# A change to a kernel

A Trainium2 kernel in Tile. Each change is traced through the code before it is run; then its result is given, and at the end why.

## The inputs

From the reference program:

~~~python
D_MODEL = 1024
BATCH = 1
SEQ = 512
DEPTH = 2
GRID_W = 64
N_MEM = 256
HEAD_DIM = 64
NA_HEADS = 6
NA_KH = 8
NA_KW = 16
DIL_PAIRS = ((128, 1), (512, 4), (2048, 16))
DIL_HEADS_PER_GROUP = 2
DIL_HEADS = 6
MEM_HEADS = 4
D_A = 384
D_B = 384
D_B_OUT = 128
D_M = 256
N_BRANCH = 3
D_IN = 3 * D_A + 3 * D_B + D_M + N_BRANCH * D_MODEL
D_FF = 2816
CONV_W = 3
Q_BLOCK = 128
RMS_EPS = 1e-6
NEG_INF = -1e30
kernel_name = 'hybrid_na_dilated_mem_encoder'
_drawn_inputs = setup_inputs
def setup_inputs(seed: int = 0) -> dict:
    key = jax.random.key(seed)
    ks = jax.random.split(key, 20)
    f32 = jnp.float32
    def nrm(k, shape, scale):
        return jax.random.normal(k, shape, f32) * scale
    def gain(k, shape):
        return 1.0 + 0.05 * jax.random.normal(k, shape, f32)
    return {
        'x': nrm(ks[0], (BATCH, SEQ, D_MODEL), 1.0),
        'mem': nrm(ks[1], (BATCH, N_MEM, D_MODEL), 1.0),
        'mem_norm_g': gain(ks[2], (D_MODEL,)),
        'g_pre_mix': gain(ks[3], (DEPTH, D_MODEL)),
        'w_in': nrm(ks[4], (DEPTH, D_MODEL, D_IN), D_MODEL ** -0.5),
        'rpb_na': nrm(ks[5], (DEPTH, NA_HEADS, 2 * NA_KH - 1, 2 * NA_KW - 1), 0.5),
        'w_mem_kv': nrm(ks[6], (DEPTH, D_MODEL, 2 * D_M), D_MODEL ** -0.5),
        'b_gate': nrm(ks[7], (DEPTH, N_BRANCH, D_MODEL), 0.1),
        'w_br_a': nrm(ks[8], (DEPTH, D_A, D_MODEL), D_A ** -0.5),
        'w_br_b': nrm(ks[9], (DEPTH, D_B_OUT, D_MODEL), D_B_OUT ** -0.5),
        'w_br_m': nrm(ks[10], (DEPTH, D_M, D_MODEL), D_M ** -0.5),
        'w_out': nrm(ks[11], (DEPTH, D_MODEL, D_MODEL), D_MODEL ** -0.5),
        'g_post_mix': gain(ks[12], (DEPTH, D_MODEL)),
        'g_pre_ffn': gain(ks[13], (DEPTH, D_MODEL)),
        'w_up': nrm(ks[14], (DEPTH, D_MODEL, 2 * D_FF), D_MODEL ** -0.5),
        'conv_w': nrm(ks[15], (DEPTH, CONV_W, 2 * D_FF), CONV_W ** -0.5),
        'conv_b': nrm(ks[16], (DEPTH, 2 * D_FF), 0.02),
        'w_down': nrm(ks[17], (DEPTH, D_FF, D_MODEL), D_FF ** -0.5),
        'g_post_ffn': gain(ks[18], (DEPTH, D_MODEL)),
    }
def setup_inputs(seed=0):
    import zlib
    import numpy as np
    out = dict(_drawn_inputs(seed))
    spreads = {}
    factors = {}
    for name, (base, spread) in spreads.items():
        noise = np.random.default_rng([zlib.crc32(name.encode()), seed]).standard_normal(out[name].shape)
        drawn = base * np.exp(spread * noise) if base else spread * noise
        out[name] = __import__('jax').numpy.asarray(drawn.astype(out[name].dtype))
    for name, factor in factors.items():
        out[name] = (out[name] * factor).astype(out[name].dtype)
    return out
~~~

## The kernel

This version passes the check below.

~~~python
import heapq
import concourse.bass as bass
import concourse.tile as tile
from concourse import mybir
from concourse._compat import with_exitstack
F32 = mybir.dt.float32
F32R = mybir.dt.float32r
AF = mybir.ActivationFunctionType
ALU = mybir.AluOpType
AX = mybir.AxisListType
D_MODEL = 1024
SEQ = 512
GRID_W = 64
N_MEM = 256
NA_HEADS = 6
MEM_HEADS = 4
D_FF = 2816
KD = D_MODEL // 128
NIN = 44
NFF = D_FF // 128
RMS_EPS = 1e-6
BIG = 1e30
HALVES = (slice(0, 256), slice(256, 512))
FULL = slice(0, 512)
FIRST = (0, 3, 6, 1, 4, 7)
ORDER = mybir.DependencyInfo(mybir.DependencyClass.NoSync, mybir.DependencyReason.DATA)
V_PRE, V_POST, V_PREF, V_POSTF, V_BG, V_CW, V_CB = 0, 8, 16, 24, 32, 56, 188
V_N = 232
LAT_QK, LAT_SM, LAT_T, LAT_V, LAT_T2 = 1.0, 4.5, 1.5, 2.0, 0.6
STEP_A, STEP_B, STEP_M = 9.0, 9.0, 5.5
SQG, LOG, GEN, KVE = {0: (), 1: ()}, {0: (), 1: ()}, 'GGVGVG', 'VVGG'
SD1 = 4.0
MARGIN = 0.3
SB = True
TAILG = (0, 2, 4, 6)
KVD, GWD, NG, LAT1 = 7.3, 1.0, 2, 12.0
class Woven:
    def __init__(self, tc):
        self.tc, self.nc = tc, tc.nc
        self.clk, self.seq = 0.0, 0
        self.jobs, self.waiting, self.flags = [], [], set()
        self.prev, self.busy = None, False
    def pe(self, inst, cost):
        ins = inst.ins
        if self.prev is not None:
            self.tc.add_manual_dep(ins, self.prev.name, ORDER, reason="issue order")
        self.prev = ins
        self.clk += cost
    def spawn(self, gen, delay=0.0):
        self.seq += 1
        heapq.heappush(self.jobs, (self.clk + delay, self.seq, gen))
    def _step(self):
        due, _, gen = heapq.heappop(self.jobs)
        self.clk = max(self.clk, due)
        self.busy = True
        got = next(gen, None)
        self.busy = False
        if got is None:
            return
        if isinstance(got, str):
            if got in self.flags:
                self.spawn(gen)
            else:
                self.waiting.append((got, gen))
        else:
            self.spawn(gen, got)
    def tick(self):
        while not self.busy and self.jobs and self.jobs[0][0] <= self.clk:
            self._step()
    def give(self, flag):
        self.flags.add(flag)
        for f, gen in [w for w in self.waiting if w[0] == flag]:
            self.spawn(gen)
        self.waiting = [w for w in self.waiting if w[0] != flag]
    def need(self, *flags):
        for f in flags:
            while f not in self.flags:
                self._step()
class Counted:
    def __init__(self, engine, wv, fixed, rate):
        self.engine, self.wv, self.fixed, self.rate, self.t = engine, wv, fixed, rate, 0.0
    def __getattr__(self, name):
        op = getattr(self.engine, name)
        def issue(*args, **kw):
            out = kw["out"] if "out" in kw else args[0]
            n = 1
            for d in out.shape[1:]:
                n *= d
            self.t = max(self.t, self.wv.clk) + self.fixed + n * self.rate
            return op(*args, **kw)
        return issue
@with_exitstack
def tile_hybrid_encoder(ctx, tc, xT, memT, memg, vecs, rpb, w_in, w_kv, w_bra, w_brb, w_brm,
                        w_out, w_up, w_down, c_ident, c_mask, c_tab0, c_tab1, out):
    nc = tc.nc
    depth = w_in.shape[0]
    const = ctx.enter_context(tc.tile_pool(name="const", bufs=1))
    wp = ctx.enter_context(tc.tile_pool(name="wp", bufs=3))
    mp = ctx.enter_context(tc.tile_pool(name="mp", bufs=32))
    hp = ctx.enter_context(tc.tile_pool(name="hp", bufs=16))
    tp = ctx.enter_context(tc.tile_pool(name="tp", bufs=2))
    sp = ctx.enter_context(tc.tile_pool(name="sp", bufs=12))
    ps_mm = ctx.enter_context(tc.tile_pool(name="ps_mm", bufs=3, space=bass.MemoryType.PSUM))
    ps_s = ctx.enter_context(tc.tile_pool(name="ps_s", bufs=2, space=bass.MemoryType.PSUM))
    ps_t = ctx.enter_context(tc.tile_pool(name="ps_t", bufs=2, space=bass.MemoryType.PSUM))
    ps_o = ctx.enter_context(tc.tile_pool(name="ps_o", bufs=1, space=bass.MemoryType.PSUM))
    uid, last_copy, last_act, crit, last_lo = [0], [None], [None], [None], {}
    wv = Woven(tc)
    def nm(s):
        uid[0] += 1
        return f"{s}_{uid[0]}"
    def big(dt=F32R, shape=(128, 512)):
        return mp.tile(list(shape), dt, tag="m", name=nm("m"))
    def htile(dt=F32R, shape=(128, 512)):
        return hp.tile(list(shape), dt, tag="h", name=nm("h"))
    def ktile(dt=F32R, shape=(128, 512)):
        return tp.tile(list(shape), dt, tag="ka", name=nm("ka"), bufs=12)
    def ytile(shape=(128, 512)):
        return tp.tile(list(shape), F32, tag="y", name=nm("y"), bufs=8)
    def small(tag, bufs, shape=(128, 256)):
        return tp.tile(list(shape), F32, tag=tag, name=nm(tag), bufs=bufs)
    def smalls(n=2):
        return sp.tile([128, n], F32, tag="st", name=nm("st"))
    def mmbank(shape=(128, 512)):
        return ps_mm.tile(list(shape), F32, tag="mm", name=nm("mm"))
    def sbank(shape=(128, 512)):
        return ps_s.tile(list(shape), F32, tag="s", name=nm("s"))
    def tbank(shape=(128, 512)):
        return ps_t.tile(list(shape), F32, tag="pt", name=nm("pt"))
    def obank(p=64):
        return ps_o.tile([p, 512], F32, tag="o", name=nm("o"))
    def f32(ap):
        return ap.bitcast(F32)
    G = nc.gpsimd
    ACT, V = Counted(nc.scalar, wv, 0.1, 0.8e-3), Counted(nc.vector, wv, 0.065, 1.05e-3)
    DUP, MDUP = G, G
    MSQ = G
    def ready(least):
        return max(least, max(ACT.t, V.t) - wv.clk + MARGIN)
    xs = [const.tile([128, 4, 512], F32, name=f"x{i}") for i in range(2)]
    x = [xs[k // 4][:, k % 4, :] for k in range(KD)]
    def load_x(half):
        for k in range(0, KD, 2):
            nc.sync.dma_start(out=xs[k // 4][:, k % 4:k % 4 + 2, half], in_=xT[:, k:k + 2, half])
    load_x(HALVES[0])
    eps = const.tile([128, 1], F32, name="eps")
    nc.gpsimd.memset(eps, RMS_EPS)
    ACT.activation(smalls(1), eps, AF.Sqrt)
    mean = const.tile([128, 1], F32, name="mean")
    nc.gpsimd.memset(mean, 1.0 / D_MODEL)
    zero = const.tile([128, 8], F32, name="zero")
    nc.gpsimd.memset(zero, 0.0)
    ident = const.tile([128, 128], F32, name="ident")
    nc.gpsimd.dma_start(out=ident, in_=c_ident)
    vec = const.tile([128, depth, V_N], F32, name="vec")
    nc.gpsimd.dma_start(out=vec, in_=vecs)
    mg = const.tile([128, KD], F32, name="mg")
    nc.gpsimd.dma_start(out=mg, in_=memg)
    mask = const.tile([128, 3, 256], F32, name="mask")
    tab0 = const.tile([128, 2, 515], F32, name="tab0")
    tab1 = const.tile([128, 2, 256], F32, name="tab1")
    def behind(ins, other):
        if other is not None and ins is not other:
            tc.add_manual_dep(ins, other.name, ORDER, reason="issue order")
    def split(src, hi, lo, eng=None):
        last_copy[0] = ACT.copy(hi, src).ins
        last_lo[eng or V] = (eng or V).tensor_sub(lo, src, f32(hi)).ins
    def weights(src, K, C, slot=None, eng=None, after=None):
        raw = wp.tile([128, K, C], F32, tag="wraw", name=nm("wraw"))
        nc.sync.dma_start(out=raw, in_=src)
        if slot is None:
            hi = wp.tile([128, K, C], F32R, tag="whi", name=nm("whi"), bufs=2)
            lo = wp.tile([128, K, C], F32R, tag="wlo", name=nm("wlo"), bufs=2)
            split(raw, hi, lo, eng)
            behind(last_copy[0], after)
            return [(hi[:, k, :], lo[:, k, :]) for k in range(K)]
        n = 512 // C
        w = []
        for k in range(0, K, n):
            c = min(n, K - k)
            hi, lo = slot(F32R, (128, c, C)), slot(F32R, (128, c, C))
            split(raw[:, k:k + c, :], hi, lo, eng)
            w += [(hi[:, i, :], lo[:, i, :]) for i in range(c)]
        return w
    def mm(ps, a, b, first, last, cost):
        wv.pe(nc.tensor.matmul(ps, a, b, start=first, stop=last), cost)
    def mm3(ps, a, b, first, last, n=512):
        (ah, al), (bh, bl) = a, b
        cost = max(n, 256) / 2400.0
        mm(ps, ah, bh, first, False, cost)
        mm(ps, ah, bl, False, False, cost)
        mm(ps, al, bh, False, last, cost)
    def transposes(ps, srcs):
        for i, s in enumerate(srcs):
            wv.pe(nc.tensor.transpose(ps[:, 128 * i:128 * i + 128], s, ident), 0.11)
    def linear(ps, w, rhs, cols=FULL, c0=0, k0=0, total=None):
        n = len(w)
        total = total or n
        for k in range(n):
            mm3(ps, [t[:, c0:c0 + 128] for t in w[k]], [t[:, cols] for t in rhs[k0 + k]],
                k0 + k == 0, k0 + k == total - 1, cols.stop - cols.start)
            wv.tick()
    def mm_stacked(ps, q, kh, kl, n):
        cost = n / 2400.0
        mm(ps, q, kh, True, False, cost)
        mm(ps, q, kl, False, True, cost)
    def part(hi, lo, src, scale):
        if scale is None:
            split(src, hi, lo)
        else:
            ACT.activation(hi, src, AF.Copy, scale=scale)
            V.scalar_tensor_tensor(out=lo, in0=src, scalar=scale, in1=f32(hi), op0=ALU.mult, op1=ALU.subtract)
    def stack_split(ps, tiles, scale=None, pv=lambda t: t, tv=lambda t: t):
        for t, row in zip(tiles, (0, 64)):
            part(tv(t[row:row + 64]), tv(t[64 - row:128 - row]), pv(ps[row:row + 64]), scale)
    def twice_split(ps, his, los, scale=None, eng=None):
        for hi, lo, row in zip(his, los, (0, 64)):
            own, other = slice(row, row + 64), slice(64 - row, 128 - row)
            part(hi[own], lo[own], ps[own], scale)
            eng.tensor_copy(hi[other], hi[own])
            eng.tensor_copy(lo[other], lo[own])
    def mm1(ps, a, b, first, last, n):
        mm(ps, a, b, first, last, 4 * n / 2400.0)
    def transpose_copy(srcs):
        ps = tbank()
        transposes(ps, srcs)
        t = big(F32)
        ACT.copy(t, ps)
        return t
    def transpose_split(srcs, slot=big):
        ps = tbank()
        transposes(ps, srcs)
        hi, lo = slot(), slot()
        split(ps, hi, lo)
        return hi, lo
    def sumsq_add(acc, src, first, slot=None, eng=None):
        if first:
            ACT.activation(acc, src, AF.Square)
        else:
            n = acc.shape[-1]
            sq = slot((128, 256)) if slot else small("sq2", 4) if n == 256 else small("sq", 1, (128, 512))
            ACT.activation(sq, src, AF.Square)
            (eng or V).tensor_add(acc, acc, sq)
    def acctile():
        return small("acc", 2, (128, 512))
    def rstd_job(accs, n, box):
        nb = n // 128
        bank = tbank((128, n + nb))
        pr, pt = bank[:, 0:n], bank[:, n:n + nb]
        for i, a in enumerate(accs):
            for b in range(nb):
                mm(pt[:, b:b + 1], a[:, 128 * b:128 * b + 128], mean, i == 0 and b == 0,
                   i == len(accs) - 1 and b == nb - 1, 0.11)
        rs = smalls(nb)
        crit[0] = ACT.activation(rs, pt, AF.Sqrt, bias=eps, scale=1.0).ins
        V.reciprocal(rs, rs)
        yield 0.8
        for b in range(nb):
            one = rs[:, b:b + 1]
            spread = bass.AP(one.tensor, one.offset, [list(one.ap[0]), [0, 128]])
            mm(pr[:, 128 * b:128 * b + 128], spread, ident, True, True, 0.22)
        box.append(pr)
    def normed(src, g, rs, hi, lo, eng=None):
        h32 = small("h32", 3)
        V.scalar_tensor_tensor(out=h32, in0=src, scalar=g, in1=rs, op0=ALU.mult, op1=ALU.mult)
        split(h32, hi, lo, eng)
    def raw_split(l, goff, k, src, hi, lo):
        g = vec[:, l, goff + k:goff + k + 1]
        ACT.activation(hi, src, AF.Copy, scale=g)
        V.scalar_tensor_tensor(out=lo, in0=src, scalar=g, in1=f32(hi), op0=ALU.mult, op1=ALU.subtract)
    def rtile():
        return tp.tile([128, 512], F32, tag="R", name=nm("R"), bufs=1)
    def scaled(ps, R):
        y = ytile()
        V.tensor_mul(y, ps, R)
        return y
    def pre_norm_job(l, goff, acc, hs, i):
        half, box = HALVES[i], []
        yield from rstd_job(acc if isinstance(acc, list) else [acc[:, half]], 256, box)
        for k in range(KD):
            normed(x[k][:, half], vec[:, l, goff + k:goff + k + 1], box[0], hs[k][0][:, half], hs[k][1][:, half],
                   G if k in LOG[l > 0 and goff == V_PRE] else V)
            crit[0] = last_copy[0]
            if k == 0:
                yield 1.2
            wv.give(f"h{l}.{goff}.{i}.{k}")
            yield 0.9
    def post_norm_tile(l, goff, m, ps, og, acc, cols, first, acc_cols=None):
        sumsq_add(acc[:, acc_cols or cols], ps, first)
        ACT.activation(og[m][:, cols], ps, AF.Copy, scale=vec[:, l, goff + m:goff + m + 1])
    def end_job(l, goff, og, acc, acc2, i, then, lat, more=()):
        half, box = HALVES[i], []
        yield lat
        yield from rstd_job([acc[:, half]] + list(more), 256, box)
        for k in range(KD):
            V.tensor_mul(og[k][:, half], og[k][:, half], box[0])
            (G if then is None and i and k in TAILG else V).tensor_add(x[k][:, half], x[k][:, half], og[k][:, half])
            if acc2 is not None:
                sumsq_add(acc2[:, half], x[k][:, half], k == 0, None, G if k in SQG[goff == V_POSTF] else V)
                yield 1.0
            else:
                nc.sync.dma_start(out=out[:, k, half], in_=x[k][:, half])
        if then is not None:
            yield 1.0
            yield from then(i)
    def factor_end_job(l, goff, og, acc, acc2, i, nxt):
        half, box = HALVES[i], []
        gnext, h, R = nxt
        yield ready(1.4)
        yield from rstd_job([acc[:, half]], 256, box)
        for k in range(KD):
            V.tensor_mul(og[k][:, half], og[k][:, half], box[0])
            V.tensor_add(x[k][:, half], x[k][:, half], og[k][:, half])
            raw_split(l, gnext, k, x[k][:, half], h[k][0][:, half], h[k][1][:, half])
            if k == 0:
                yield 0.6
            wv.give(f"h{l}.{gnext}.{i}.{k}")
            yield 1.05
        for k in range(KD):
            sumsq_add(acc2[:, half], x[k][:, half], k == 0)
        yield 3.5
        box = []
        yield from rstd_job([acc2[:, half]], 256, box)
        ACT.copy(R[:, half], box[0])
        if i == 1:
            yield 0.6
            wv.give(f"R{l}.{gnext}")
    def h_tiles():
        return [(htile(), htile()) for _ in range(KD)]
    def mem_norm_job(l, hm, slot):
        raws = []
        for k2 in range(KD // 2):
            t = slot(F32, (128, 2, N_MEM))
            nc.scalar.dma_start(out=t, in_=memT[:, 2 * k2:2 * k2 + 2, :])
            raws += [t[:, 0, :], t[:, 1, :]]
        acc = small("h32", 3)
        for k in range(KD):
            sumsq_add(acc, raws[k], k == 0, None, MSQ if l else V)
        yield 14.0
        box = []
        yield from rstd_job([acc], N_MEM, box)
        for k in range(KD):
            t = slot(F32R, (128, 2, N_MEM))
            normed(raws[k], mg[:, k:k + 1], box[0], t[:, 0, :], t[:, 1, :])
            hm.append((t[:, 0, :], t[:, 1, :]))
        yield 1.2
        wv.give(f"mem{l}")
    def mem_v_job(l, vT, vm):
        yield 1.2
        pt = sbank((128, 2, 128))
        transposes(pt.rearrange("p a b -> p (a b)"), [vT[:, 128 * j:128 * j + 128] for j in range(2)])
        t = big(F32R, (128, 2, 2, 2, 64))
        split(pt.rearrange("p a (b d) -> p a b d", b=2), t[:, :, :, 0, :], t[:, :, :, 1, :])
        vm.append(t)
        wv.give(f"vm{l}.{len(vm)}")
    def mem_kv(l, hm, km, vm, pre=()):
        wv.need(f"mem{l}")
        for m in range(4):
            w = pre[m] if pre else weights(w_kv[l, m], KD, 128)
            ps = mmbank((128, N_MEM))
            linear(ps, w, hm, slice(0, N_MEM))
            if m < 2:
                t, u = big(F32R, (128, 2, N_MEM)), big(F32R, (128, 2, N_MEM))
                twice_split(ps, (t[:, 0, :], t[:, 1, :]), (u[:, 0, :], u[:, 1, :]), None, MDUP)
                km.append((t, u))
            else:
                vT = big(F32, (128, 256))
                ACT.copy(vT, ps)
                wv.spawn(mem_v_job(l, vT, vm))
    def group_weights(srcs, engs):
        return [weights(s, KD, 128, big, e) for s, e in zip(srcs, engs)]
    def group_banks():
        return [mmbank(), mmbank(), sbank(), sbank(), obank(128), tbank()]
    def run_group(grp, hs, half, flag, cols=None, side=2):
        n = len(hs)
        ws, pss = grp
        for i in range(0, len(ws), side):
            for k in range(n):
                if flag:
                    wv.need(f"{flag}.{k}")
                rhs = [t[:, half] for t in hs[k]]
                for w, ps in zip(ws[i:i + side], pss[i:i + side]):
                    mm3(ps[:, cols or half], w[k], rhs, k == 0, k == n - 1, 256)
                wv.tick()
    def proj(l, m, hs, after=None):
        w = weights(w_in[l, m], KD, 128, after=after)
        ps = mmbank()
        linear(ps, w, hs)
        return ps
    def v_split(srcs):
        ps = tbank((128, 2, 2, 2, 64))
        transposes(ps.rearrange("p a b c d -> p (a b c d)"), srcs)
        out = []
        for a in range(2):
            t = big(F32R, (128, 2, 2, 2, 64))
            split(ps[:, a], t[:, :, :, 0, :], t[:, :, :, 1, :])
            out += [[t[:, b, c] for c in range(2)] for b in range(2)]
        return out
    def mm_values(po, v, p, cols, first, last, n, view=lambda t: t):
        cost = n / 2400.0
        for i in ((1, 0) if last else (0, 1)):
            if i == 0:
                mm(cols(po), v.rearrange("p a b -> p (a b)"), view(p[0]), first, last, cost)
            else:
                mm(cols(po[0:64]), v[:, 0, :], view(p[1]), False, False, cost)
    def out_split(po, hi, lo, view=lambda t: t):
        split(view(po[0:64]), hi, lo)
        V.tensor_add(lo, view(po[64:128]), f32(lo))
    def v_job(vT, vs, flag, transpose=v_split):
        yield ready(LAT_V)
        vs.append(transpose([vT[:, 128 * j:128 * j + 128] for j in range(4)]))
        yield 1.5
        wv.give(flag)
    def softmax_rows(P, S, negmax):
        den = smalls(1)
        ACT.activation(P, S, AF.Exp, bias=negmax, scale=-1.0, accum_out=den)
        V.reciprocal(den, den)
        V.tensor_scalar_mul(P, P, den)
    def a_block(ap):
        return ap.rearrange("p (i b c) -> p b i c", i=8, b=4)
    def a_q(ps, qkv):
        tiles = (big(), big())
        stack_split(ps, tiles, None, a_block, lambda t: t.rearrange("p (b i c) -> p b i c", b=4, i=8))
        qkv[0].append(tiles)
    def a_k(ps, qkv):
        kk = [ktile(F32R, (128, 528)) for _ in range(4)]
        for t in kk:
            nc.gpsimd.tensor_copy(t[:, 0:8], zero)
            nc.gpsimd.tensor_copy(t[:, 520:528], zero)
        inner = [t[:, 8:520] for t in kk]
        twice_split(ps, inner[:2], inner[2:], -0.125, DUP)
        qkv[1].append(kk)
    def a_v(ps, qkv, flag):
        vT = small("sq", 1, (128, 512))
        ps3 = ps.rearrange("p (r c) -> p r c", r=8)
        vv = vT.rearrange("p (j r c) -> p j r c", j=4, r=8)
        ACT.copy(vv[:, 1:4], ps3[:, :, 8:56].rearrange("p r (j c) -> p j r c", j=3))
        V.tensor_copy(vv[:, 0, :, 8:16], ps3[:, :, 0:8])
        V.tensor_copy(vv[:, 0, :, 0:8], ps3[:, :, 56:64])
        wv.spawn(v_job(vT, qkv[2], flag))
    def kwin(t, b):
        ap = t[:, 16 * b:16 * b + 480]
        return bass.AP(ap.tensor, ap.offset, [list(ap.ap[0]), [16, 2], [64, 8], [1, 16]])
    def a_bias(l, h):
        n01, n2r = ytile((128, 2, 256)), ytile((128, 2, 256))
        raw = n2r[:, 1, :]
        behind(nc.gpsimd.dma_start(out=raw, in_=rpb[l, h]).ins, last_lo.get(G))
        neg = (n01[:, 0, :], n01[:, 1, :], n01[:, 1, :], n2r[:, 0, :])
        for c, n in ((0, neg[0]), (1, neg[1]), (2, neg[3])):
            nc.gpsimd.tensor_sub(n, mask[:, c, :], raw)
        return neg
    def a_head_job(l, h, qkv, neg, oa):
        qs, ks, vs = qkv
        pr, row = h // 2, 64 * (h % 2)
        q, k, kl = qs[pr][h % 2], ks[pr][h % 2], ks[pr][2 + h % 2]
        P = []
        for bp in range(2):
            s = sbank((128, 2, 256))
            for b2 in range(2):
                b = 2 * bp + b2
                qsl = slice(128 * b, 128 * b + 128)
                mm_stacked(s[:, b2, :], q[:, qsl], kwin(k, b), kwin(kl, b), 256)
            S = ytile((128, 2, 256))
            for b2 in range(2):
                b = 2 * bp + b2
                m = smalls(1)
                V.tensor_tensor_reduce(out=S[:, b2, :], in0=s[:, b2, :], in1=neg[b],
                                               op0=ALU.add, op1=ALU.min, accum_out=m, scale=1.0, scalar=3e38)
                softmax_rows(S[:, b2, :], S[:, b2, :], m)
                P.append(S[:, b2, :])
            yield LAT_QK if bp == 0 else ready(LAT_SM)
        c0, c1 = slice(0, 128), slice(128, 256)
        t0 = transpose_split([P[0][:, c0], P[3][:, c1], P[0][:, c1], P[1][:, c0]])
        yield ready(LAT_T2)
        t1 = transpose_split([P[1][:, c1], P[2][:, c0], P[2][:, c1], P[3][:, c0]])
        yield ready(LAT_T)
        po = obank(128)
        four = lambda t: t.rearrange("p (b q) -> p b q", b=4)
        order = ((0, t0, 0, lambda t: four(t)[:, 0:4:3, :]), (2, t1, 0, lambda t: t[:, 128:384]),
                 (1, t0, 256, lambda t: t[:, 0:256]), (3, t1, 256, lambda t: t[:, 256:512]))
        for i, (j, t, off, cols) in enumerate(order):
            mm_values(po, vs[pr][j][h % 2], [u[:, off:off + 256] for u in t], cols, i == 0, i == 3, 256,
                      (lambda u: u.rearrange("p (b q) -> p b q", b=2)) if j == 0 else (lambda u: u))
        if h % 2 == 0:
            oa.append((big(), big()))
        dh, dl = oa[pr]
        out_split(po, a_block(dh[row:row + 64, :]), a_block(dl[row:row + 64, :]),
                  lambda t: four(t).rearrange("p b (i c) -> p b i c", i=8))
        yield 1.5
        wv.give(f"oa{l}.{h}")
    def b_cls(ap):
        return ap.rearrange("p (j r) -> p r j", r=4)
    def r3(t):
        return t.rearrange("p (r j) -> p r j", r=4)
    def b_q(g, ps, qkv):
        if g > 0:
            tiles = (big(F32), big(F32))
            for t, row in zip(tiles, (0, 64)):
                G.memset(t[64 - row:128 - row, :], 0.0)
                ACT.activation(r3(t[row:row + 64]), b_cls(ps[row:row + 64]), AF.Copy, scale=-0.125)
            qkv[0].append(tiles)
            return
        tiles = (big(), big())
        stack_split(ps, tiles, -0.125, b_cls, r3)
        qkv[0].append(tiles)
    def b_k(g, ps, qkv):
        if g > 0:
            t = big(F32)
            ACT.copy(r3(t), b_cls(ps))
            qkv[1].append(t)
            return
        kk = [big() for _ in range(4)]
        twice_split(ps, kk[:2], kk[2:], None, DUP)
        qkv[1].append(kk)
    def b_v(g, ps, qkv, flag):
        vT = small("sq", 1, (128, 512))
        if g == 0:
            ACT.copy(vT, ps)
        else:
            ACT.copy(r3(vT), b_cls(ps))
        wv.spawn(v_job(vT, qkv[2], flag, transpose_copy if g else v_split))
    def b_job(l, sl, cp, qkv, po, ob):
        qs, ks, vs = qkv
        row = 64 * sl
        P, S1 = [], ytile((128, 2, 256))
        for c2 in range(2):
            r = 2 * cp + c2
            rsl = slice(128 * r, 128 * r + 128)
            S = ytile()
            s0 = sbank()
            mm_stacked(s0, qs[0][sl][:, rsl], ks[0][sl], ks[0][2 + sl], 512)
            m0, m1 = smalls(1), smalls(1)
            V.tensor_tensor_reduce(out=S, in0=s0, in1=tab0[:, sl, 3 - r:515 - r],
                                           op0=ALU.add, op1=ALU.min, accum_out=m0, scale=1.0, scalar=3e38)
            s1 = sbank((128, 2, 128))
            for g in (1, 2):
                mm1(s1[:, g - 1, :], qs[g][sl][:, rsl], ks[g][:, rsl], True, True, 128)
            V.tensor_tensor_reduce(out=S1[:, c2, :], in0=s1.rearrange("p a b -> p (a b)"), in1=tab1[:, sl, :],
                                           op0=ALU.add, op1=ALU.min, accum_out=m1, scale=1.0, scalar=3e38)
            V.tensor_tensor(out=m0, in0=m0, in1=m1, op=ALU.min)
            d0, d1 = smalls(1), smalls(1)
            ACT.activation(S, S, AF.Exp, bias=m0, scale=-1.0, accum_out=d0)
            ACT.activation(S1[:, c2, :], S1[:, c2, :], AF.Exp, bias=m0, scale=-1.0, accum_out=d1)
            V.tensor_add(d0, d0, d1)
            V.reciprocal(d0, d0)
            V.tensor_scalar_mul(S, S, d0)
            V.tensor_scalar_mul(S1[:, c2, :], S1[:, c2, :], d0)
            P.append([S[:, 128 * i:128 * i + 128] for i in range(4)]
                     + [S1[:, c2, 128 * i:128 * i + 128] for i in range(2)])
            yield LAT_QK if c2 == 0 else ready(LAT_SM)
        tt = []
        for i in range(3):
            tt.append((transpose_copy if i == 2 else transpose_split)(
                [P[c2][2 * i + a] for a in range(2) for c2 in range(2)]))
            yield ready(LAT_T2) if i < 2 else ready(LAT_T)
        for kt in range(4):
            off = 256 * (kt % 2)
            mm_values(po, vs[0][kt][sl], [t[:, off:off + 256] for t in tt[kt // 2]],
                      lambda t: t[:, 256 * cp:256 * cp + 256], kt == 0 and cp == 0, kt == 3 and cp == 1, 256)
            if kt != 2:
                continue
            for g in (1, 2):
                for c2 in range(2):
                    r = 2 * cp + c2
                    vsl = slice(128 * r + row, 128 * r + row + 64)
                    off = 256 * (g - 1) + 128 * c2
                    mm1(po[0:64, 128 * r:128 * r + 128], vs[g][:, vsl], tt[2][:, off:off + 128], False, False, 128)
        if cp == 1:
            dh, dl = ob
            out_split(po, b_cls(dh[row:row + 64, :]), b_cls(dl[row:row + 64, :]), r3)
            yield 1.5
            wv.give(f"ob{l}.{sl}")
    def m_q(ps, qm):
        tiles = (ktile(), ktile())
        stack_split(ps, tiles, -0.125)
        qm.append(tiles)
    def m_head_job(l, h, qm, km, vm, om):
        pr, row = h // 2, 64 * (h % 2)
        q, (kh, kl) = qm[pr][h % 2], km[pr]
        P = []
        for qp in range(2):
            s = sbank((128, 2, 256))
            for q2 in range(2):
                qsl = slice(128 * (2 * qp + q2), 128 * (2 * qp + q2) + 128)
                mm_stacked(s[:, q2, :], q[:, qsl], kh[:, h % 2, :], kl[:, h % 2, :], 256)
            m = smalls(2)
            V.tensor_reduce(out=m, in_=s, op=ALU.min, axis=AX.X)
            S = ytile((128, 2, 256))
            for q2 in range(2):
                softmax_rows(S[:, q2, :], s[:, q2, :], m[:, q2:q2 + 1])
                P.append(S[:, q2, :])
            yield LAT_QK if qp == 0 else ready(LAT_SM)
        tt = []
        for kt in range(2):
            tt.append(transpose_split([P[q][:, 128 * kt:128 * kt + 128] for q in range(4)]))
            yield ready(LAT_T2) if kt == 0 else ready(LAT_T)
        po = obank(128)
        for kt in range(2):
            mm_values(po, vm[pr][:, kt, h % 2], tt[kt], lambda t: t, kt == 0, kt == 1, 512)
        if h % 2 == 0:
            om.append((big(), big()))
        dh, dl = om[pr]
        out_split(po, dh[row:row + 64, :], dl[row:row + 64, :])
        yield 1.5
        wv.give(f"om{l}.{h}")
    def attention_job(l, qkva, qkvb, qm, km, vm, oa, ob, om):
        neg = a_bias(l, 0)
        for h in range(NA_HEADS):
            yield f"va{l}.{h // 2}"
            nxt = a_bias(l, h + 1) if h + 1 < NA_HEADS else None
            wv.spawn(a_head_job(l, h, qkva, neg, oa))
            neg = nxt
            yield STEP_A
        for g in range(3):
            yield f"vb{l}.{g}"
        yield f"oa{l}.5"
        ob.append((ktile(), ktile()))
        for sl in range(2):
            po = obank(128)
            for cp in range(2):
                wv.spawn(b_job(l, sl, cp, qkvb, po, ob[0]))
                yield STEP_B
            yield f"ob{l}.{sl}"
        yield f"qm{l}"
        for h in range(MEM_HEADS):
            wv.spawn(m_head_job(l, h, qm, km, vm, om))
            yield STEP_M
    def gated(l, br, m, hs, wbr, c0, ob, acc):
        psg = proj(l, 20 + 8 * br + m, hs)
        gs = ytile()
        c = V_BG + 8 * br + m
        last_act[0] = ACT.activation(gs, psg, AF.Sigmoid, bias=vec[:, l, c:c + 1], scale=1.0).ins
        psb = mmbank()
        linear(psb, wbr, ob, FULL, c0)
        if br == 0:
            V.tensor_mul(acc[m], psb, gs)
        else:
            V.tensor_mul(gs, psb, gs)
            (V if br == 2 and m >= 6 else G).tensor_add(acc[m], acc[m], gs)
    def conv(l, m, ps, R):
        u, y = scaled(ps, R), ytile()
        col = lambda o: vec[:, l, o + m:o + m + 1]
        ACT.activation(y, u, AF.Identity, bias=col(V_CB), scale=col(V_CW + 44))
        V.scalar_tensor_tensor(out=y[:, 1:512], in0=u[:, 0:511], scalar=col(V_CW), in1=y[:, 1:512],
                                       op0=ALU.mult, op1=ALU.add)
        V.scalar_tensor_tensor(out=y[:, 0:511], in0=u[:, 1:512], scalar=col(V_CW + 88), in1=y[:, 0:511],
                                       op0=ALU.mult, op1=ALU.add)
        return y
    def sublayer_end(l, goff, w_of, rhs, n_half, then, lat=(1.4, 1.8), mid=None, fill=()):
        with tc.issue_after(last_act[0]):
            ACT.activation(smalls(1), eps, AF.Sqrt)
        og = [ytile() for _ in range(KD)]
        acc = acctile()
        acc2 = acctile() if then is not None else None
        n0 = KD - n_half
        total = len(rhs)
        def one(m, ps, parts, cols, first):
            k0 = 0
            for w in parts:
                w = w()
                linear(ps, w, rhs, cols, 0, k0, total)
                k0 += len(w)
            post_norm_tile(l, goff, m, ps, og, acc, cols, first)
        for m in range(n0):
            one(m, mmbank(), w_of(m, None), FULL, m == 0)
            if m < len(fill):
                fill[m]()
        ws = {m: [p() for p in w_of(m, m - n0)] for m in range(n0, KD)}
        if mid is not None:
            mid()
        more = []
        for i, half in enumerate(HALVES):
            order = list(range(n0, KD) if i == 0 else range(KD - 1, n0 - 1, -1))
            while order:
                n = 2 if n0 == 0 and i == 0 and len(order) == KD else 1
                pair, order = order[:n], order[n:]
                pss = [(sbank if SB and n0 == 0 and m % 2 else mmbank)((128, 256)) for m in pair]
                run_group(([sum(ws[m], []) for m in pair], pss), rhs, half, None, slice(0, 256))
                for m, ps in zip(pair, pss):
                    if then is None and i and not order:
                        more.append(small("sq2", 4))
                        post_norm_tile(l, goff, m, ps, og, more[0], half, True, slice(0, 256))
                    else:
                        post_norm_tile(l, goff, m, ps, og, acc, half, n0 == 0 and len(order) + len(pair) == KD and m == pair[0])
            if isinstance(then, tuple):
                wv.spawn(factor_end_job(l, goff, og, acc, acc2, i, then))
            else:
                wv.spawn(end_job(l, goff, og, acc, acc2, i, None if then is None else (lambda i: then(acc2, i)), lat[i], more))
    def first_squares(half):
        sqs = [ytile((128, 256)) for _ in range(KD)]
        for k in range(KD):
            ACT.activation(sqs[k], x[k][:, half], AF.Square)
            if k % 2:
                V.tensor_add(sqs[k], sqs[k], sqs[k - 1])
            if k in (3, 5):
                V.tensor_add(sqs[k], sqs[k], sqs[k - 2])
        return sqs[5::2]
    hs = h_tiles()
    wv.spawn(pre_norm_job(0, V_PRE, first_squares(HALVES[0]), hs, 0))
    gw = group_weights([w_in[0, m] for m in FIRST[:2]], (V, G))
    load_x(HALVES[1])
    wv.need(f"h0.{V_PRE}.0.{KD - 1}")
    with tc.issue_after(last_copy[0]):
        sqs = first_squares(HALVES[1])
    wv.spawn(pre_norm_job(0, V_PRE, sqs, hs, 1), SD1)
    gw += group_weights([w_in[0, m] for m in FIRST[2:]], (V, G, V, G))
    for t, c in ((mask, c_mask), (tab0, c_tab0), (tab1, c_tab1)):
        nc.sync.dma_start(out=t, in_=c)
    hm = []
    wv.spawn(mem_norm_job(0, hm, big), 6.0)
    km, vm = [], []
    for l in range(depth):
        pss = group_banks()
        for i in range(2):
            run_group((gw, pss), hs, HALVES[i], f"h{l}.{V_PRE}.{i}")
        fence = crit[0]
        if l == 0:
            mem_kv(l, hm, km, vm)
        qkva, qkvb, qm, oa, ob, om = ([], [], []), ([], [], []), [], [], [], []
        wv.spawn(attention_job(l, qkva, qkvb, qm, km, vm, oa, ob, om))
        for pr in range(3):
            for i, evac in enumerate((a_q, a_k, a_v)):
                ps = pss[3 * pr + i] if pr < 2 else proj(l, 3 * i + pr, hs, fence if i < 2 else None)
                evac(ps, qkva, *([f"va{l}.{pr}"] if i == 2 else []))
        for g in range(3):
            if g > 0:
                wv.need(f"oa{l}.{2 * g - 1}")
            b_q(g, proj(l, 9 + g, hs), qkvb)
            b_k(g, proj(l, 12 + g, hs), qkvb)
            b_v(g, proj(l, 15 + g, hs), qkvb, f"vb{l}.{g}")
        wv.need(f"oa{l}.5")
        for i in range(2):
            m_q(proj(l, 18 + i, hs), qm)
        wv.give(f"qm{l}")
        acc = [None] * KD
        for m in range(KD):
            if m == 4:
                wv.need(f"ob{l}.1")
            acc[m] = big(F32)
            gated(l, 0, m, hs, weights(w_bra[l, m], 3, 128, big), 0, oa, acc)
        for m in range(KD):
            if m % 4 == 0:
                wb = weights(w_brb[l, m // 4], 1, 512, big)
            gated(l, 1, m, hs, wb, 128 * (m % 4), ob, acc)
        wv.need(*[f"om{l}.{h}" for h in range(MEM_HEADS)])
        ms = []
        for m in range(KD):
            if m % 2 == 0:
                wb = weights(w_brm[l, m // 2], 2, 256, big)
            gated(l, 2, m, hs, wb, 128 * (m % 2), om, acc)
            hi, lo = big(), big()
            split(acc[m], hi, lo)
            ms.append((hi, lo))
        up = (0, 22, 1, 23)
        hs, R, gw = h_tiles(), rtile(), []
        sublayer_end(l, V_POST, lambda m, i: [lambda: weights(w_out[l, m], KD, 128, None if i in (None, 3) else ktile)],
                     ms, 4, (V_PREF, hs, R), fill=[lambda m=m: gw.extend(group_weights([w_up[l, m]], (V,))) for m in up])
        pss = dict(zip(up, (sbank(), sbank(), obank(128), mmbank())))
        rest = [m for j in range(NFF) for m in (j, j + NFF) if m not in pss]
        ahead = [weights(w_up[l, rest[0]], KD, 128)]
        for i in range(2):
            run_group((gw, list(pss.values())), hs, HALVES[i], f"h{l}.{V_PREF}.{i}", None, 4)
        fs, held, flag = [], [], f"R{l}.{V_PREF}"
        def mixed(j, pair):
            ys = [conv(l, j + NFF * i, p, R) for i, p in enumerate(pair)]
            last_act[0] = ACT.activation(ys[0], ys[0], AF.Gelu_apprx_tanh).ins
            V.tensor_mul(ys[0], ys[0], ys[1])
            hi, lo = (big if j < 16 else ktile)(), (big if j < 16 else ktile)()
            split(ys[0], hi, lo)
            fs.append((hi, lo))
        for j in range(NFF):
            pair = []
            for m in (j, j + NFF):
                if m in pss:
                    pair.append(pss[m])
                    continue
                w = ahead.pop()
                rest.pop(0)
                if rest:
                    ahead.append(weights(w_up[l, rest[0]], KD, 128))
                pair.append(mmbank())
                linear(pair[-1], w, hs)
                if held:
                    wv.need(flag)
                    mixed(*held.pop(0))
            held.append((j, pair))
            if not rest:
                ahead.append(weights(w_down[l, 0, :, 0:8, :], 8, 128))
            if j > 2 or j == NFF - 1:
                while held:
                    mixed(*held.pop(0))
        def w_of(m, i):
            return [lambda p0=p0, pn=pn: ahead.pop() if ahead else weights(w_down[l, m, :, p0:p0 + pn, :], pn, 128,
                                                 htile if i is not None and (i == 1 or p0 == 16) else None)
                    for p0, pn in ((0, 8), (8, 8), (16, 6))]
        if l == depth - 1:
            sublayer_end(l, V_POSTF, w_of, fs, 2, None)
            while wv.jobs:
                wv._step()
        else:
            hm, km, vm = [], [], []
            wv.spawn(mem_norm_job(l + 1, hm, htile), 20.0)
            box, pre = [], []
            def then(a, i, l=l, box=box):
                if i == 0:
                    box.extend(h_tiles())
                return pre_norm_job(l + 1, V_PRE, a, box, i)
            gw = []
            def kv_ahead(l=l, pre=pre, gw=gw):
                pre.append(weights(w_kv[l + 1, 0], KD, 128, htile))
                yield KVD
                for i in (1, 2, 3):
                    yield 0.9
                    pre.append(weights(w_kv[l + 1, i], KD, 128, big, G if KVE[i] == 'G' else V))
                wv.give(f"kv{l + 1}")
                for m in range(NG):
                    yield GWD
                    gw.extend(group_weights([w_in[l + 1, FIRST[m]]], [G if GEN[m] == 'G' else V]))
                wv.give(f"gw{l + 1}")
            sublayer_end(l, V_POSTF, w_of, fs, 1, then, (1.4, LAT1), lambda: wv.spawn(kv_ahead()))
            wv.need(f"kv{l + 1}")
            mem_kv(l + 1, hm, km, vm, pre)
            wv.need(f"gw{l + 1}")
            gw += group_weights([w_in[l + 1, m] for m in FIRST[NG:]], [G if e == 'G' else V for e in GEN[NG:]])
            wv.need(f"h{l + 1}.{V_PRE}.0.0")
            hs = box
def _consts():
    import numpy as np
    f32 = np.float32
    ident = np.eye(128, dtype=f32)
    mask = np.empty((3, 128, 256), f32)
    for n, b in enumerate((0, 1, 3)):
        c = 16 * b + np.arange(16)
        kc = 16 * b - 8 + np.arange(32)
        start = np.clip(c - 8, 0, GRID_W - 16)[:, None]
        ok = (kc[None, :] >= start) & (kc[None, :] < start + 16)
        ok = np.broadcast_to(ok.reshape(1, 16, 2, 1, 16), (8, 16, 2, 8, 16)).reshape(128, 256)
        mask[n] = np.where(ok, 0.0, BIG)
    mask = np.ascontiguousarray(mask.transpose(1, 0, 2))
    slopes = (f32(2.0) ** (-f32(8.0) * np.arange(1, 7, dtype=f32) / f32(6.0))).astype(f32)
    j = np.arange(128)
    dj = j[:, None] - j[None, :]
    tab0 = np.empty((128, 2, 515), f32)
    tab1 = np.empty((128, 2, 2, 128), f32)
    for s in range(2):
        d = np.abs(np.arange(515)[None, :] - 3 - 4 * j[:, None])
        tab0[:, s] = np.where(d <= 64, slopes[s] * d.astype(f32), BIG)
        d = np.abs(4 * dj).astype(f32)
        tab1[:, s, 0] = np.where(np.abs(dj) <= 64, slopes[2 + s] * d, BIG)
        tab1[:, s, 1] = np.where(dj % 4 == 0, slopes[4 + s] * d, BIG)
    return {"c_ident": ident, "c_mask": mask,
            "c_tab0": tab0, "c_tab1": tab1.reshape(128, 2, 256)}
def _layout(inputs):
    import numpy as np
    g = {k: np.asarray(v) for k, v in inputs.items()}
    L = g["w_in"].shape[0]
    def tiles(w, c):
        d, n = w.shape[1:]
        return np.ascontiguousarray(w.reshape(L, d // 128, 128, n // c, c).transpose(0, 3, 2, 1, 4))
    def cols(v):
        return v.reshape(L, -1, 128)
    a = {}
    a["xT"] = np.ascontiguousarray(g["x"][0].T.reshape(KD, 128, SEQ).transpose(1, 0, 2))
    a["memT"] = np.ascontiguousarray(g["mem"][0].T.reshape(KD, 128, N_MEM).transpose(1, 0, 2))
    a["memg"] = np.ascontiguousarray(g["mem_norm_g"].reshape(KD, 128).T)
    vec = np.concatenate([cols(g["g_pre_mix"]), cols(g["g_post_mix"]), cols(g["g_pre_ffn"]), cols(g["g_post_ffn"]),
                          cols(g["b_gate"]), cols(g["conv_w"]), cols(g["conv_b"])], axis=1)
    a["vecs"] = np.ascontiguousarray(vec.transpose(2, 0, 1))
    pad = np.zeros((L, NA_HEADS, 15, 31 + 32), g["rpb_na"].dtype)
    pad[..., 16:47] = g["rpb_na"]
    i, cc, t, r, c = np.ogrid[:8, :16, :2, :8, :16]
    a["rpb"] = np.ascontiguousarray(pad[:, :, r - i + 7, 16 * t + c - 8 - cc + 31].reshape(L, NA_HEADS, 128, 256))
    a["w_in"] = tiles(g["w_in"], 128)
    a["w_kv"] = tiles(g["w_mem_kv"], 128)
    a["w_bra"] = tiles(g["w_br_a"], 128)
    a["w_brb"] = tiles(g["w_br_b"], 512)
    a["w_brm"] = tiles(g["w_br_m"], 256)
    a["w_out"] = tiles(g["w_out"], 128)
    a["w_up"] = tiles(g["w_up"], 128)
    a["w_down"] = tiles(g["w_down"], 128)
    a.update(_consts())
    return a
_INS = ["xT", "memT", "memg", "vecs", "rpb", "w_in", "w_kv", "w_bra", "w_brb", "w_brm", "w_out", "w_up", "w_down",
        "c_ident", "c_mask", "c_tab0", "c_tab1"]
def kernel(**inputs):
    import numpy as _np
    import concourse.bacc as _bacc
    import concourse.tile as _tile
    from concourse import mybir as _mybir
    from concourse.bass_utils import run_bass_kernel_spmd as _run
    nc = _bacc.Bacc("TRN2", target_bir_lowering=False, num_devices=1)
    laid = _layout(inputs)
    arrays, args = {}, []
    for name in _INS:
        a = laid[name]
        arrays[f"in_{name}_dram"] = a
        args.append(nc.dram_tensor(f"in_{name}_dram", a.shape, _mybir.dt.from_np(a.dtype), kind="ExternalInput").ap())
    args.append(nc.dram_tensor("out_0_dram", (128, KD, SEQ), F32, kind="ExternalOutput").ap())
    with _tile.TileContext(nc) as tc:
        tile_hybrid_encoder(tc, *args)
    r = _run(nc, [arrays], core_ids=[0])
    got = r.results[0]["out_0_dram"]
    return _np.ascontiguousarray(got.transpose(1, 0, 2).reshape(D_MODEL, SEQ).T)[None]
~~~

## The check

Each version is built for the chip and then run in the instruction-level simulator with its race detector on. The run must end, and the outputs must be finite and agree with the reference within bounds. A version can fail by a data race, a semaphore race, a deadlock, NaN or inf, wrong values, a read of memory that it has not written, or a refusal by the build. The simulator fills memory that was never written with NaN and refuses most reads of bytes that still belong to an earlier tile. Tile gives a tile its slot at its first write; tiles of one tag take their slots in the order in which the code first writes them, while other ready work may be reordered; a deadlock over slots is found when the kernel is built.

## Change 1, to the kernel above

~~~diff
--- before.py
+++ after.py
@@ -139,10 +139,11 @@
         return max(least, max(ACT.t, V.t) - wv.clk + MARGIN)
     xs = [const.tile([128, 4, 512], F32, name=f"x{i}") for i in range(2)]
     x = [xs[k // 4][:, k % 4, :] for k in range(KD)]
-    def load_x(half):
-        for k in range(0, KD, 2):
+    def load_x(half, ks=range(0, KD, 2)):
+        for k in ks:
             nc.sync.dma_start(out=xs[k // 4][:, k % 4:k % 4 + 2, half], in_=xT[:, k:k + 2, half])
-    load_x(HALVES[0])
+    g0 = const.tile([128, KD], F32, name="g0")
+    nc.scalar.dma_start(out=g0, in_=vecs[:, 0, V_PRE:V_PRE + KD])
     eps = const.tile([128, 1], F32, name="eps")
     nc.gpsimd.memset(eps, RMS_EPS)
     ACT.activation(smalls(1), eps, AF.Sqrt)
@@ -165,9 +166,15 @@
     def split(src, hi, lo, eng=None):
         last_copy[0] = ACT.copy(hi, src).ins
         last_lo[eng or V] = (eng or V).tensor_sub(lo, src, f32(hi)).ins
-    def weights(src, K, C, slot=None, eng=None, after=None):
-        raw = wp.tile([128, K, C], F32, tag="wraw", name=nm("wraw"))
-        nc.sync.dma_start(out=raw, in_=src)
+    def load_w(src, K, C, ks=None, raw=None):
+        if raw is None:
+            raw = wp.tile([128, K, C], F32, tag="wraw", name=nm("wraw"))
+        ks = ks or slice(0, K)
+        nc.sync.dma_start(out=raw[:, ks, :], in_=src[:, ks, :])
+        return raw
+    def weights(src, K, C, slot=None, eng=None, after=None, raw=None):
+        if raw is None:
+            raw = load_w(src, K, C)
         if slot is None:
             hi = wp.tile([128, K, C], F32R, tag="whi", name=nm("whi"), bufs=2)
             lo = wp.tile([128, K, C], F32R, tag="wlo", name=nm("wlo"), bufs=2)
@@ -264,8 +271,7 @@
         h32 = small("h32", 3)
         V.scalar_tensor_tensor(out=h32, in0=src, scalar=g, in1=rs, op0=ALU.mult, op1=ALU.mult)
         split(h32, hi, lo, eng)
-    def raw_split(l, goff, k, src, hi, lo):
-        g = vec[:, l, goff + k:goff + k + 1]
+    def raw_split(g, src, hi, lo):
         ACT.activation(hi, src, AF.Copy, scale=g)
         V.scalar_tensor_tensor(out=lo, in0=src, scalar=g, in1=f32(hi), op0=ALU.mult, op1=ALU.subtract)
     def rtile():
@@ -311,7 +317,7 @@
         for k in range(KD):
             V.tensor_mul(og[k][:, half], og[k][:, half], box[0])
             V.tensor_add(x[k][:, half], x[k][:, half], og[k][:, half])
-            raw_split(l, gnext, k, x[k][:, half], h[k][0][:, half], h[k][1][:, half])
+            raw_split(vec[:, l, gnext + k:gnext + k + 1], x[k][:, half], h[k][0][:, half], h[k][1][:, half])
             if k == 0:
                 yield 0.6
             wv.give(f"h{l}.{gnext}.{i}.{k}")
@@ -378,7 +384,7 @@
             for k in range(n):
                 if flag:
                     wv.need(f"{flag}.{k}")
-                rhs = [t[:, half] for t in hs[k]]
+                rhs = [t if half == FULL else t[:, half] for t in hs[k]]
                 for w, ps in zip(ws[i:i + side], pss[i:i + side]):
                     mm3(ps[:, cols or half], w[k], rhs, k == 0, k == n - 1, 256)
                 wv.tick()
@@ -695,33 +701,75 @@
             if k in (3, 5):
                 V.tensor_add(sqs[k], sqs[k], sqs[k - 2])
         return sqs[5::2]
-    hs = h_tiles()
-    wv.spawn(pre_norm_job(0, V_PRE, first_squares(HALVES[0]), hs, 0))
-    gw = group_weights([w_in[0, m] for m in FIRST[:2]], (V, G))
+    def first_norm_job(i, R):
+        half, box = HALVES[i], []
+        sqs = first_squares(half)
+        yield 2.0
+        yield from rstd_job(sqs, 256, box)
+        if i == 0:
+            ACT.copy(R[:, half], box[0])
+        for k in range(KD):
+            normed(x[k][:, half], g0[:, k:k + 1], box[0], hs[k][0][:, half], hs[k][1][:, half])
+            crit[0] = last_copy[0]
+            if k == 0:
+                yield 1.2
+            wv.give(f"h0.{V_PRE}.{i}.{k}")
+            yield 0.9
+    hs, R = h_tiles(), rtile()
+    nc.gpsimd.memset(R[:, HALVES[1]], 1.0)
+    xg = [big(F32R, (128, 2, 256)) for _ in range(KD)]
+    xg = [(t[:, 0, :], t[:, 1, :]) for t in xg]
+    gw, raws = [], []
+    hi_lo = [([], []) for _ in range(2)]
+    for n in range(2):
+        load_x(HALVES[0], (2 * n,))
+        if n == 0:
+            raws = [load_w(w_in[0, m], KD, 128, slice(0, 4)) for m in FIRST[:2]]
+        else:
+            for m, raw in zip(FIRST, raws):
+                load_w(w_in[0, m], KD, 128, slice(4, 8), raw)
+    load_x(HALVES[0], (4, 6))
+    parts = [[], []]
+    for n in range(2):
+        for k in (2 * n, 2 * n + 1):
+            raw_split(g0[:, k:k + 1], x[k][:, HALVES[0]], *xg[k])
+        for part_, raw in zip(parts, raws):
+            hi, lo = big(F32R, (128, 4, 128)), big(F32R, (128, 4, 128))
+            split(raw[:, 4 * n:4 * n + 4, :], hi, lo)
+            part_ += [(hi[:, i, :], lo[:, i, :]) for i in range(4)]
+    for k in range(4, KD):
+        raw_split(g0[:, k:k + 1], x[k][:, HALVES[0]], *xg[k])
+    gw = parts
+    gw += group_weights([w_in[0, m] for m in FIRST[2:4]], (V, V))
     load_x(HALVES[1])
-    wv.need(f"h0.{V_PRE}.0.{KD - 1}")
-    with tc.issue_after(last_copy[0]):
-        sqs = first_squares(HALVES[1])
-    wv.spawn(pre_norm_job(0, V_PRE, sqs, hs, 1), SD1)
-    gw += group_weights([w_in[0, m] for m in FIRST[2:]], (V, G, V, G))
+    wv.spawn(first_norm_job(1, R), 9.0)
+    wv.spawn(first_norm_job(0, R), 24.0)
+    pss = group_banks()
+    run_group((gw, pss[:2]), xg, FULL, None, HALVES[0])
+    gw += group_weights([w_in[0, m] for m in FIRST[4:]], (V, V))
     for t, c in ((mask, c_mask), (tab0, c_tab0), (tab1, c_tab1)):
         nc.sync.dma_start(out=t, in_=c)
-    hm = []
-    wv.spawn(mem_norm_job(0, hm, big), 6.0)
-    km, vm = [], []
+    run_group((gw[2:], pss[2:]), xg, FULL, None, HALVES[0])
+    run_group((gw, pss), hs, HALVES[1], f"h0.{V_PRE}.1")
+    hm, km, vm = [], [], []
+    wv.spawn(mem_norm_job(0, hm, big), 10.0)
     for l in range(depth):
-        pss = group_banks()
-        for i in range(2):
-            run_group((gw, pss), hs, HALVES[i], f"h{l}.{V_PRE}.{i}")
+        if l == 0:
+            wv.need(f"h0.{V_PRE}.0.{KD - 1}")
+            pss = [scaled(ps, R) for ps in pss]
+        else:
+            pss = group_banks()
+            for i in range(2):
+                run_group((gw, pss), hs, HALVES[i], f"h{l}.{V_PRE}.{i}")
         fence = crit[0]
-        if l == 0:
-            mem_kv(l, hm, km, vm)
         qkva, qkvb, qm, oa, ob, om = ([], [], []), ([], [], []), [], [], [], []
         wv.spawn(attention_job(l, qkva, qkvb, qm, km, vm, oa, ob, om))
         for pr in range(3):
             for i, evac in enumerate((a_q, a_k, a_v)):
                 ps = pss[3 * pr + i] if pr < 2 else proj(l, 3 * i + pr, hs, fence if i < 2 else None)
                 evac(ps, qkva, *([f"va{l}.{pr}"] if i == 2 else []))
+        if l == 0:
+            mem_kv(l, hm, km, vm)
         for g in range(3):
             if g > 0:
                 wv.need(f"oa{l}.{2 * g - 1}")
~~~

### Trace

1. Hunks in order.
   - `load_x` takes `ks`. `g0` is a new [128, 8] const tile loaded on the ACT queue from `vecs[:, 0, 0:8]`.
   - `load_w` splits the `wraw` load; `weights` takes an optional `raw`.
   - `raw_split` takes the gain directly, and `factor_end_job` passes the same slice of `vec` as before.
   - `run_group` uses the rhs whole when `half == FULL`.
   - The start is rewritten: `first_norm_job`, an `R` tile, eight `xg` tiles of tag m, piecewise DMAs, and half 0 multiplied unnormalized.
   - In layer 0 the banks are scaled by `R` into y tiles. `mem_norm_job` starts later, and `mem_kv` moves behind the A evacuations.

2. `g0` costs 32 bytes per partition. Its writer is its own DMA, ahead of every `raw_split` and `normed` that reads it. The slice `V_PRE:V_PRE + KD` is 0:8, the gain that `vec[:, 0, 0 + k]` held. A [128,1] scale on a Copy activation is a form the engine takes.

3. `load_w`: are any `wraw` bytes read unwritten? For `FIRST[:2]`, trip n=0 writes rows 0:4 of both raws and n=1 passes `raw` and writes rows 4:8. The splits read `raw[:, 0:4]`, then `raw[:, 4:8]`. Elsewhere `ks or slice(0, K)` covers the tile, K=1 and K=6 included. Tag wraw has three slots: two raws, then the loads of `FIRST[2]` and `FIRST[3]`; the fourth waits for the first raw's splits, which depend on nothing later.

4. Tag m at the start: `xg` 8, `parts` 2×2×2 = 8, and four `group_weights` of 4 tiles each = 16. The total is 32, equal to `bufs=32`. Does a 33rd tile precede a release? `mem_norm_job` is spawned after all three `run_group` calls and does not run inside them; `first_norm_job` uses tags y, h32, st, pt, h and R, not m. The count fits.

5. First group: `run_group((gw, pss[:2]), xg, FULL, None, HALVES[0])`. `gw` has four entries there; for i=2, `pss[2:4]` of a two-element list is empty, so only ticks happen. For i=0, k=0 starts and k=7 stops. rhs is `xg` [128,256], the output is `ps[:, 0:256]`. The second call covers weights 2..5 with banks 2..5. No weight is skipped or doubled.

6. Half 1 goes to the same banks with start at k=0. As the Trainium skill's PSUM page states, first_mm clears the bank's written bits, not its data. Half 0's sums are complete by then, because the PE chain in `Woven.pe` orders the issue and matmuls complete in program order. The columns are disjoint, so half 0 stays.

7. Banks: `group_banks` takes 2 mm, 2 s, 1 o and 1 of the two pt banks, held until `scaled`. `rstd_job` needs the other pt. Can both norm jobs hold one at once? Job 1 is due at 9 and needs about 2 + 0.8 + 1.2 + 0.9·7; with tick lag its last `normed` falls near 22. Job 0 is due at 24. Even when close, job 1's pt is freed by VectorE reads that depend on no later PE work. No cycle.

8. y tags: job 1 takes 8 square tiles, consumed by the mean matmuls near 12; job 0 takes 8 at 24, consumed near 26. `scaled` then takes 6 after `need(h0.0.0.7)`, and `a_bias(l, 0)` takes 2, making 8. Further y tiles come with head 0, after all six were evacuated in program order. `a_v` for pr=1 waits for the single sq slot, freed by pr=0's transposes. Those need only the first `vT`, a pt bank and earlier PE work, so the wait ends.

9. `R`: the memset writes 256:512, job 0's `ACT.copy(R[:, half], box[0])` writes 0:256. The copy precedes flag `h0.0.0.7`, which the main flow needs before `scaled` traces, so all 512 columns have writers. Values: half 0 is W·(g·x)·rstd, half 1 is normalized times 1.0. `box[0]` holds rstd per column on every partition, so the elementwise product is right. The later `rtile()` reuses the slot after these reads.

10. hs: half 1 is written first, half 0 later. `run_group` on half 1 slices 256:512 only; `proj` reads whole tiles after the need on job 0, and job 1's flags were needed by `run_group`. The closure name `hs` is rebound only later.

11. Evacuations now read SBUF y tiles. In `stack_split`, `tensor_sub` reads `ps[row:row + 64]` and `t[row:row + 64]`: equal start partitions, so not the two-quadrant pair the Trainium skill warns of. In `twice_split` both inputs are `own`. `a_v` copies whole partitions.

12. `mem_kv` moved: does tag m overflow while heads run? Raws and hm peak at 9, as each raw frees after two `normed`. Estimated clock: attention begins near 35, head 0 near 47, head 1 near 56, `mem0` near 58, the end of `mem_kv` near 72. Near 70: q 4, v 4, oa 2, head tiles 4, hm 8, km 4, vT and vm about 2, giving 28. With head 1 lagging it is about 29–30. Two heads both between `t0` and `po` would exceed 32, but that span is about 2 plus lag against `STEP_A` 9. The count is tight, without a shown cycle.

13. `vm` and `km` are lists filled before the memory heads, which come only after `ob{l}.1` and `qm{l}`. `sbank` in `mem_v_job` is transient, and each head reads its s bank in the step that wrote it. `last_lo.get(G)` may be None, which `behind` accepts. `fence` is job 0's copy, traced earlier, so the added edge points backwards.

14. Weighing: no wrong index, unwritten read or illegal operand was found. The riskiest new access is `scaled(ps, R)`, closed by `wv.need(f"h0.{V_PRE}.0.{KD - 1}")` and the memset of half 1. The residual risk is a slot deadlock in tag m around the moved `mem_kv`. A pass is expected.

Verdict before the run: it passes the check (chance of passing: 80 in 100).

### Result

The version passed the check. It also gave the right result on a Trainium2 chip.

## Why change 1 passed

A near version deadlocked:

~~~text
DeadlockException: Deadlock detected!
Tile m_280_1367 (needed by I-1369, InstTensorCopy from kernel.py::90) is waiting for a slot of tag 'm' of pool 'mp' (bufs=32); all of that tag's slots are held by m_125_753, m_126_754, m_152_859, m_153_862, m_155_870, m_156_873, m_181_988, m_183_993, m_185_998, m_187_1003, m_189_1008, m_191_1013, m_193_1018, m_195_1023, m_205_1052, m_206_1053, m_212_1073, m_213_1076, m_223_1127, m_224_1128, m_225_1129, m_226_1130, m_246_1218, m_247_1219, m_249_1228, m_250_1229, m_256_1268, m_257_1269, m_263_1308, m_264_1309, m_273_1342, m_274_1343.
[cut]
~~~

From that version to this one:

~~~diff
--- before.py
+++ after.py
@@ -769,4 +769,6 @@
                 ps = pss[3 * pr + i] if pr < 2 else proj(l, 3 * i + pr, hs, fence if i < 2 else None)
                 evac(ps, qkva, *([f"va{l}.{pr}"] if i == 2 else []))
+        if l == 0:
+            mem_kv(l, hm, km, vm)
         for g in range(3):
             if g > 0:
@@ -775,6 +777,4 @@
             b_k(g, proj(l, 12 + g, hs), qkvb)
             b_v(g, proj(l, 15 + g, hs), qkvb, f"vb{l}.{g}")
-            if g == 0 and l == 0:
-                mem_kv(l, hm, km, vm)
         wv.need(f"oa{l}.5")
         for i in range(2):
~~~

The place most likely to break was the placement of `mem_kv`, which change 1 moved out of its old position ahead of all attention work. Tag `m` has `bufs=32`. The eight `hm` tiles live until `mem_kv`'s last `linear`, while heads are already taking `m` tiles.

The line that keeps it right is `if l == 0:` with `mem_kv(l, hm, km, vm)` before `for g in range(3):`. The eight `hm` tiles are then read for the last time before group 0 of the B branch creates its eight: two in `b_q`, four in `b_k`, two in `v_split`.

The near version called `mem_kv` after `b_v` of `g == 0`, so both eights could be live together. Its message lists 32 holders. By their numbering, m_181 to m_195 in odd steps are likely `hm`, and m_223 to m_226 likely the four `b_k` tiles. m_280 found no slot.

The matmuls that would free `hm` likely stood behind that request, since `Woven.pe` chains every PE instruction to the one before. Which instruction pair closes the cycle is cut from the message.

The rule comes from the code and the message: a tag's live tiles must fit its `bufs` when releases wait on chained PE work that stands behind the request for a further tile.

The trace in hindsight. The forecast was right. One detail is false: step 8 has all eight square tiles consumed by the mean matmuls, but `first_squares` returns `sqs[5::2]`, two tiles, and the other six are last read by `V.tensor_add`; its slot count stands. Step 12 decided it: it singled out tag `m` around the moved `mem_kv` and put the load at 28 to 30 of 32. That load rests on estimated clock times, a guess, and the step did not count the eight `g == 0` tiles that follow, so it does not show why this placement fits. Step 14 named `scaled(ps, R)` as the riskiest access and a slot deadlock in `m` around the moved `mem_kv` as the residual risk; the near run failed by the second. The result settles step 12's doubt for this build: no slot cycle. It also fits the closures on the banks, on `R` and on the eight y slots.

To carry over. When a block that releases many tiles of a shared tag is moved among jobs woven into one PE order, list the long-lived tiles created before its last read, and check whether they fit the tag's `bufs` together with the tiles it still holds.
